# A change to a kernel

A Trainium2 kernel in Tile for eight cores. Each change is traced through the code before it is run; then its result is given, and at the end why.

## The inputs

From the reference program:

~~~python
D_MODEL = 1024
BATCH = 1
SEQ = 256
DEPTH = 2
DEC_BATCH = 1
DEC_SEQ = 2048
PAST_LEN = 256
GRID_W = 64
N_HEADS = 8
N_KV_HEADS = 2
HEAD_DIM = D_MODEL // 16
ATTN_W = N_HEADS * HEAD_DIM
KV_W = N_KV_HEADS * HEAD_DIM
CONV_W = D_MODEL // 4
POOL_W = D_MODEL // 4
POOL_WINDOWS = (2, 4, 8, 16)
POOL_GROUP = POOL_W // len(POOL_WINDOWS)
MIX_W = ATTN_W + CONV_W + POOL_W
SPLIT_SIZES = (ATTN_W, KV_W, KV_W, ATTN_W, CONV_W, CONV_W, CONV_W, CONV_W, POOL_W, POOL_W)
IN_W = sum(SPLIT_SIZES)
SPLIT_IDX = [int(i) for i in np.cumsum(SPLIT_SIZES)[:-1]]
CONV_K = 3
ROPE_THETA = 10000.0
Q_BLOCK = 128
EPS = 1e-6
kernel_name = "hybrid_dit_parallel_heads_step"
_drawn_inputs = setup_float32
def setup_float32(seed: int = 0) -> dict:
    key = jax.random.key(0)
    ks = jax.random.split(key, 20)
    f32 = jnp.float32
    nrm = lambda k, shape, s: jax.random.normal(k, shape, f32) * s
    return {
        "x_prompt": nrm(ks[0], (BATCH, SEQ, D_MODEL), 1.0),
        "x_sample": nrm(ks[1], (DEC_BATCH, DEC_SEQ, D_MODEL), 1.0),
        "cache_k": nrm(ks[2], (DEC_BATCH, DEPTH, PAST_LEN, N_KV_HEADS, HEAD_DIM), 1.0),
        "cache_v": nrm(ks[3], (DEC_BATCH, DEPTH, PAST_LEN, N_KV_HEADS, HEAD_DIM), 1.0),
        "c": nrm(ks[4], (DEC_BATCH, D_MODEL), 1.0),
        "c_ctx": nrm(ks[5], (D_MODEL,), 1.0),
        "norm_g": 1.0 + nrm(ks[6], (DEPTH, D_MODEL), 0.05),
        "w_ada": nrm(ks[7], (DEPTH, D_MODEL, 3 * D_MODEL), 0.5 * D_MODEL ** -0.5),
        "b_ada": nrm(ks[8], (DEPTH, 3 * D_MODEL), 0.02),
        "w_in": nrm(ks[9], (DEPTH, D_MODEL, IN_W), D_MODEL ** -0.5),
        "q_norm_g": 1.0 + nrm(ks[10], (DEPTH, HEAD_DIM), 0.05),
        "k_norm_g": 1.0 + nrm(ks[11], (DEPTH, HEAD_DIM), 0.05),
        "conv_w": nrm(ks[12], (DEPTH, CONV_K, CONV_W), CONV_K ** -0.5),
        "conv_b": nrm(ks[13], (DEPTH, CONV_W), 0.02),
        "pool_w": nrm(ks[14], (DEPTH, len(POOL_WINDOWS), POOL_GROUP, POOL_GROUP), POOL_GROUP ** -0.5),
        "pool_scale": 1.0 + nrm(ks[15], (DEPTH, POOL_W), 0.1),
        "w_out": nrm(ks[16], (DEPTH, MIX_W, D_MODEL), MIX_W ** -0.5),
        "final_g": 1.0 + nrm(ks[17], (D_MODEL,), 0.05),
    }
def setup_float32(seed=0):
    import zlib
    import numpy as np
    out = dict(_drawn_inputs(seed))
    spreads = {}
    factors = {'cache_k': 8.0, 'cache_v': 8.0, 'q_norm_g': 8.0, 'conv_b': 8.0, 'pool_scale': 4.511}
    for name, (base, spread) in spreads.items():
        noise = np.random.default_rng([zlib.crc32(name.encode()), seed]).standard_normal(out[name].shape)
        drawn = base * np.exp(spread * noise) if base else spread * noise
        out[name] = __import__('jax').numpy.asarray(drawn.astype(out[name].dtype))
    for name, factor in factors.items():
        out[name] = (out[name] * factor).astype(out[name].dtype)
    return out
def setup_inputs():
    return {k: jnp.asarray(v).astype(jnp.bfloat16) for k, v in setup_float32(0).items()}
~~~

## The kernel

This version passes the check below.

~~~python
import numpy as np
import ml_dtypes
from concourse import mybir
import concourse.bass as bass
ACT = mybir.ActivationFunctionType
ALU = mybir.AluOpType
AX = mybir.AxisListType
BF = mybir.dt.bfloat16
F32 = mybir.dt.float32
NC = 8
TS, TP = 256, 32
T = TS + TP
SM, PR = slice(TP, T), slice(0, TP)
SWAP = [i + 16 if i < 16 else i - 16 for i in range(32)]
SAFE = 60.0 * 8.0
EPS = 1e-6
GROUPS = [list(range(NC))]
CORES = ("core_a", "core_b", "hbm")
def input_shard_spec():
    return {
        "x_prompt": (None, CORES, None),
        "x_sample": (None, CORES, None),
        "w_ada": (None, None, CORES),
        "b_ada": (None, CORES),
    }
def _const_mats():
    ident = np.eye(128)
    ones = np.ones((128, 128))
    blk = np.kron(np.eye(2), np.ones((64, 64)))
    sel = np.zeros((128, 64))
    for h in range(4):
        for q in range(32):
            sel[h * 32 + q, (h // 2) * 32 + q] = 1.0
    return np.concatenate([ident, ones, blk, sel], axis=1).astype(ml_dtypes.bfloat16)
def _tables():
    n = 2048
    row = np.repeat(np.arange(n // 64), 64).astype(np.float32)
    col = np.tile(np.arange(64), n // 64).astype(np.float32)
    inv = 1.0 / (10000.0 ** (np.arange(0, 32, 2, dtype=np.float32) / 32))
    cs = np.zeros((128, 2, n), np.float32)
    for p in range(128):
        d = p % 64
        ang = (row if d < 32 else col) * inv[d % 16]
        cs[p, 0], cs[p, 1] = np.cos(ang), np.sin(ang) * (-1.0 if d % 32 < 16 else 1.0)
    cs = cs.reshape(128, 2, NC, TS).transpose(2, 0, 1, 3).reshape(NC * 128, 2 * TS)
    ic = np.zeros((NC, 128, 2, T), np.float32)
    for gi, win in enumerate((2, 4, 8, 16)):
        for nn, per, off in ((2048, TS, TP), (256, TP, 0)):
            t = np.arange(nn)
            lo = np.clip(t - win // 2, 0, nn - 1)
            hi = np.clip(t - win // 2 + win - 1, 0, nn - 1)
            iv = (1.0 / (hi - lo + 1)).astype(np.float32)
            for r in range(NC):
                ic[r, (gi % 2) * 64:(gi % 2) * 64 + 64, gi // 2, off:off + per] = iv[r * per:(r + 1) * per]
    return cs, ic.reshape(NC * 128, 2 * T)
def kernel(tc, ins, outs):
    nc = tc.nc
    o_yp, o_ys, o_nk, o_nv = outs
    mats_d = nc.inline_tensor(_const_mats(), name="k_mats")
    cs_np, ic_np = _tables()
    cs_d = nc.inline_tensor(cs_np, name="k_rope")
    ic_d = nc.inline_tensor(ic_np, name="k_icnt")
    def after(inst, dep, sync=False):
        kind = mybir.DependencyClass.Sync if sync else mybir.DependencyClass.NoSync
        tc.add_manual_dep(inst.ins, dep.ins.name, mybir.DependencyInfo(kind, mybir.DependencyReason.DATA),
                          reason="order")
    with (
        tc.sbuf_pool(name="cst", bufs=1) as cst,
        tc.sbuf_pool(name="wts", bufs=1) as wts,
        tc.sbuf_pool(name="lay", bufs=1) as lay,
        tc.sbuf_pool(name="wk", bufs=2) as wk,
        tc.psum_pool(name="pA", bufs=2) as pA,
        tc.psum_pool(name="pM", bufs=2) as pM,
        tc.psum_pool(name="pV", bufs=2) as pV,
    ):
        def psA(shape=(128, 2, 512), dt=F32):
            return pA.tile(list(shape), dt, name="psA", tag="A")
        def psM(shape=(128, 512), dt=F32):
            return pM.tile(list(shape), dt, name="psM", tag="M")
        def psV(shape=(128, 512), dt=F32):
            return pV.tile(list(shape), dt, name="psV", tag="V")
        nc.scalar.preload_act_table_set("natural_log_exp_and_others")
        cc2 = cst.tile([16, 128], BF, name="cc2")
        nc.sync.dma_start(out=cc2[0:8, :], in_=ins["c"].rearrange("o (b p) -> (o b) p", p=128))
        nc.scalar.dma_start(out=cc2[8:16, :], in_=ins["c_ctx"].rearrange("(b p) -> b p", p=128))
        mats = cst.tile([128, 448], BF, name="mats")
        nc.sync.dma_start(out=mats[:], in_=mats_d[:, :])
        wada = [wts.tile([128, 8, 384], BF, name="wada", tag="wada")]
        nc.scalar.dma_start(out=wada[0][:], in_=ins["w_ada"][0].rearrange("(k p) c -> p k c", p=128))
        xs = wts.tile([128, 2, 1024], BF, name="xs", tag="wY")
        nc.sync.dma_start(out=xs[:], in_=ins["x_sample"][0].rearrange("(b p) d -> p b d", p=128))
        xp = wts.tile([32, 1024], BF, name="xp", tag="w_out")
        nc.sync.dma_start(out=xp[:], in_=ins["x_prompt"][0])
        ident, ones, blk1, sel = mats[:, 0:128], mats[:, 128:256], mats[:, 256:384], mats[:, 384:448]
        vr = cst.tile([50, 128], BF, name="vr")
        for r0, n, ap in (
            (16, 6, ins["b_ada"].rearrange("l (b p) -> (l b) p", p=128)),
            (0, 16, ins["norm_g"].rearrange("l (b p) -> (l b) p", p=128)),
            (22, 12, ins["conv_w"].rearrange("l k (b p) -> (l k b) p", p=128)),
            (34, 4, ins["conv_b"].rearrange("l (b p) -> (l b) p", p=128)),
            (38, 4, ins["pool_scale"].rearrange("l (b p) -> (l b) p", p=128)),
            (42, 8, ins["final_g"].rearrange("(b p) -> b p", p=128)),
        ):
            nc.gpsimd.dma_start(out=vr[r0:r0 + n, :], in_=ap)
        vg = cst.tile([4, 64], BF, name="vg")
        nc.gpsimd.dma_start(out=vg[0:2, :], in_=ins["q_norm_g"][:, :])
        nc.gpsimd.dma_start(out=vg[2:4, :], in_=ins["k_norm_g"][:, :])
        pid = nc.partition_id()
        w_in = ins["w_in"]
        w_parts = {"kv": (512, 256), "q": (0, 512), "u": (2304, 256), "hc": (1280, 256), "cc": (1792, 256),
                   "za": (768, 512), "bc": (1536, 256), "zc": (2048, 256), "zp": (2560, 256)}
        w_place = {"u": ("wX", 0), "hc": ("wX", 256), "cc": ("wX", 512), "zp": ("wX", 768),
                   "za": ("wY", 0), "bc": ("wY", 512), "zc": ("wY", 768)}
        def load_w(l, W, big, names, gate=None):
            for nm in names:
                if nm == "out":
                    t = wts.tile([128, 8, 1024], BF, name="w_out", tag="w_out")
                    d = nc.sync.dma_start(out=t[:], in_=ins["w_out"][l].rearrange("(k p) c -> p k c", p=128))
                else:
                    c0, n = w_parts[nm]
                    tag, off = w_place.get(nm, (nm, 0))
                    if tag not in big:
                        size = 1024 if tag in ("wX", "wY") else n
                        big[tag] = wts.tile([128, 8, size], BF, name="w_" + tag, tag=tag)
                    t = big[tag][:, :, off:off + n]
                    d = nc.sync.dma_start(out=t, in_=w_in[l, :, c0:c0 + n].rearrange("(k p) c -> p k c", p=128))
                if gate is not None:
                    after(d, gate, sync=True)
                W[nm] = t
        eps_t = cst.tile([128, 1], F32, name="eps")
        nc.vector.memset(eps_t[:], EPS)
        pv = cst.tile([128, 54], F32, name="pv")
        ps = psM((128, 512), BF)
        nc.tensor.transpose(ps[:, 0:16], cc2[:, :], ident[0:16, 0:16])
        cf = cst.tile([128, 16], F32, name="cf")
        nc.vector.tensor_copy(cf[:], ps[:, 0:16])
        ec = cst.tile([128, 16], F32, name="ec")
        nc.scalar.activation(ec[:], cf[:], ACT.Exp, scale=-1.0)
        s2 = cst.tile([128, 16], F32, name="s2")
        nc.vector.tensor_scalar(ec[:], ec[:], 1.0, None, ALU.add)
        nc.vector.reciprocal(ec[:], ec[:])
        nc.vector.tensor_tensor(s2[:], cf[:], ec[:], ALU.mult)
        csil = cst.tile([128, 8, 2, 2], BF, name="csil")
        s2v = s2[:].rearrange("p (c b) -> p b c", c=2)
        nc.vector.tensor_copy(csil[:, :, 0, :], s2v)
        nc.vector.tensor_tensor(csil[:, :, 1, :], s2v, csil[:, :, 0, :], ALU.subtract)
        cwh = pv[:, 22:42]
        def params():
            ps = psM((128, 512), BF)
            nc.tensor.transpose(ps[:, 0:50], vr[:, :], ident[0:50, 0:50])
            nc.tensor.transpose(ps[0:64, 50:54], vg[:, :], ident[0:4, 0:4])
            nc.vector.tensor_copy(pv[:, 0:50], ps[:, 0:50])
            for hf in range(2):
                nc.vector.tensor_copy(pv[64 * hf:64 * hf + 64, 50:54], ps[0:64, 50:54])
        def modulation(l, first=False):
            ps = psM()
            for j in range(3):
                for k in range(8):
                    nc.tensor.matmul(ps[:, 4 * j:4 * j + 4], lhsT=wada[l][:, k, j * 128:(j + 1) * 128],
                                     rhs=csil[:, k, :, :].rearrange("p h c -> p (h c)"),
                                     start=(k == 0), stop=(k == 7))
            if first:
                params()
            pj = ps[:, 0:12].rearrange("p (j h c) -> p j h c", h=2, c=2)
            ml = cst.tile([128, 3, 2], F32, name=f"ml{l}")
            nc.vector.tensor_tensor(ml[:], pj[:, :, 0, :],
                                    pv[:, 16 + 3 * l:19 + 3 * l].unsqueeze(2).to_broadcast([128, 3, 2]), ALU.add)
            last = nc.vector.tensor_tensor(ml[:], pj[:, :, 1, :], ml[:], ALU.add)
            mod = cst.tile([128, 8, 6], F32, name=f"mod{l}")
            with tc.collective(replica_groups=GROUPS, shared_outs=[mod[:]], sems=1) as cc:
                (recv,) = cc.sems
                inc = cc.remote_dma_broadcast_einops(mod[:], ml[:].rearrange("p j c -> p (j c)"), remote_sem=recv,
                                                     repeat="R p f -> S p R f")
                cc.wait_inc(recv, inc, acquire=[mod[:]])
            m24 = mod[:].rearrange("p r (j c) -> p (r j) c", c=2)
            A = cst.tile([128, 8, 2], F32, name=f"A{l}")
            nc.vector.scalar_tensor_tensor(
                A[:], m24[:, 8:16, :], 1.0,
                pv[:, 8 * l:8 + 8 * l].unsqueeze(2).to_broadcast([128, 8, 2]), ALU.add, ALU.mult)
            return (A, m24[:, 0:8, :], m24[:, 16:24, :]), last
        m0, gate0 = modulation(0, first=True)
        mods = [m0]
        Ws, bigs = [{}, {}], [{}, {}]
        load_w(0, Ws[0], bigs[0], ["kv"])
        xT = cst.tile([128, 8, T], F32, name="xT")
        xps = []
        for hb in range(2):
            ps = psA((128, 4, 512), BF)
            for j in range(4):
                b = 4 * hb + j
                nc.tensor.transpose(ps[:, j, PR], xp[:, b * 128:(b + 1) * 128], ident[0:32, 0:32])
                for tb in range(2):
                    nc.tensor.transpose(ps[:, j, TP + tb * 128:TP + (tb + 1) * 128],
                                        xs[:, tb, b * 128:(b + 1) * 128], ident)
            nc.vector.tensor_copy(xT[:, 4 * hb:4 * hb + 4, :], ps[:, :, 0:T])
            xps.append(ps)
        KT = [[cst.tile([128, 18, 128], BF, name=f"KT{g}_{l}") for g in range(2)] for l in range(2)]
        VA = [cst.tile([128, 18, 2, 65], BF, name=f"VA_{l}") for l in range(2)]
        KP = [cst.tile([128, 8, TP], BF, name=f"KP_{l}") for l in range(2)]
        VP = [cst.tile([128, 8, TP], BF, name=f"VP_{l}") for l in range(2)]
        HG = [cst.tile([128, 10, 72], BF, name=f"HG_{l}") for l in range(2)]
        Q = [cst.tile([128, 4, TS], BF, name=f"Q{g}") for g in range(2)]
        QP = cst.tile([128, 4, TP], BF, name="QP")
        bdw = []
        def cache_loads(l, dep=None):
            kc = wk.tile([128, 2, 128], BF, name="kc")
            nc.gpsimd.memset(VA[l][:, 16:18, :, 64:65], 1.0)
            nc.gpsimd.memset(HG[l][:], 0.0)
            ds = [nc.sync.dma_start(out=kc[:], in_=ins["cache_k"][0, l].rearrange("(b p) g d -> p b (g d)", p=128))]
            for b in range(2):
                ds.append(nc.sync.dma_start(out=VA[l][:, 16 + b, :, 0:64],
                                            in_=ins["cache_v"][0, l, b * 128:(b + 1) * 128]))
            for d in ds:
                if dep is not None:
                    after(d, dep, sync=True)
            return kc
        def cache_tiles(l, kc):
            ps = psM((128, 512), BF)
            for b in range(2):
                nc.tensor.transpose(ps[:, b * 128:(b + 1) * 128], kc[:, b, :], ident)
            for g in range(2):
                for hf in range(2):
                    nc.vector.tensor_copy(KT[l][g][hf * 64:hf * 64 + 64, 16:18, :],
                                          ps[g * 64:g * 64 + 64, 0:256].rearrange("p (b k) -> p b k", b=2))
                nc.gpsimd.memset(KT[l][g][64:65, 16:18, :], -1.0)
        def pool_weights(l, dep):
            t = cst.tile([128, 2, 128], BF, name=f"bdw{l}")
            nc.gpsimd.memset(t[:], 0.0)
            for gi in range(4):
                p0 = (gi % 2) * 64
                after(nc.sync.dma_start(out=t[p0:p0 + 64, gi // 2, p0:p0 + 64], in_=ins["pool_w"][l, gi]), dep,
                      sync=True)
            bdw.append(t)
        kc0 = cache_loads(0)
        cs = cst.tile([128, 2, TS], F32, name="cs")
        nc.sync.dma_start(out=cs[:], in_=cs_d[bass.ds(pid * 128, 128), :].rearrange("p (a t) -> p a t", a=2))
        load_w(0, Ws[0], bigs[0], ["q"], gate0)
        load_w(0, Ws[0], bigs[0], ["u", "hc", "cc", "za"], gate0)
        def score_limit():
            ps = psM((128, 4, 64))
            for r in range(4):
                nc.tensor.matmul(ps[0:1, r, :], lhsT=ident[0:4, r:r + 1], rhs=vg[:, :], start=True, stop=True)
            gm = cst.tile([1, 4], F32, name="gm")
            nc.vector.tensor_reduce(gm[:], ps[0:1], AX.X, ALU.max, apply_absolute_value=True)
            nc.vector.tensor_tensor(lim[:], gm[:, 0:2], gm[:, 2:4], ALU.mult)
            nc.vector.tensor_scalar(lim[:], lim[:], 64.0, -SAFE, ALU.mult, ALU.add)
        lim = cst.tile([1, 2], F32, name="lim")
        def rstd(c0, c1, ps, sq_eng, src=None):
            n = c1 - c0
            for b in range(0, 8, 2):
                sq = wk.tile([128, 2, T], BF, name="sq")
                xv = xT[:, b:b + 2, c0:c1] if src is None else src[b // 4][:, b % 4:b % 4 + 2, c0:c1]
                if sq_eng is nc.scalar:
                    nc.scalar.activation(sq[:, :, 0:n], xv, ACT.Square)
                else:
                    sq_eng.tensor_tensor(sq[:, :, 0:n], xv, xv, ALU.mult)
                for j in range(2):
                    nc.tensor.matmul(ps[:, 0:n], lhsT=ones, rhs=sq[:, j, 0:n], start=(b + j == 0), stop=(b + j == 7))
            rs = wk.tile([128, T], F32, name="rs", bufs=1)
            nc.scalar.activation(rs[:, 0:n], ps[:, 0:n], ACT.Ln, scale=1.0 / 1024, bias=eps_t[:])
            nc.scalar.activation(rs[:, 0:n], rs[:, 0:n], ACT.Exp, scale=-0.5)
            return rs
        def silu(out, z, n, on_act):
            e = wk.tile([128, T], F32, name="esl")
            nc.scalar.activation(e[:, 0:n], z, ACT.Exp, scale=-1.0)
            if on_act:
                nc.scalar.activation(e[:, 0:n], e[:, 0:n], ACT.Ln, bias=1.0)
                nc.scalar.activation(e[:, 0:n], e[:, 0:n], ACT.Exp, scale=-1.0)
            else:
                nc.gpsimd.tensor_scalar(e[:, 0:n], e[:, 0:n], 1.0, None, ALU.add)
                nc.vector.reciprocal(e[:, 0:n], e[:, 0:n])
            nc.vector.tensor_tensor(out, z, e[:, 0:n], ALU.mult)
        CH = ((0, TP + 128), (TP + 128, T))
        class Layer:
            pass
        def make_layer(l):
            L = Layer()
            W = Ws[l]
            A, SH, GT = mods[l]
            st = {}
            def tiles():
                st["xn"] = lay.tile([128, 8, T], BF, name="xn")
                st["xlo"] = lay.tile([128, 8, TS], BF, name="xlo")
                st["mall"] = lay.tile([128, 2, 2, 4], BF, name="mall")
                st["VL"] = lay.tile([128, 2, 2, 65], BF, name="VL")
                st["KPl"] = lay.tile([128, 64], BF, name="KPl")
                nc.gpsimd.memset(st["VL"][:, :, :, 64:65], 1.0)
                st["KD"] = [[lay.tile([128, 128], BF, name=f"KD{g}{qb}") for g in range(2)] for qb in range(2)]
            def modulate(qb, rs, r0, xn_eng):
                xn = st["xn"]
                c0 = TP + qb * 128
                xm = wk.tile([128, 8, 128], F32, name="xm")
                for b in range(8):
                    nc.vector.scalar_tensor_tensor(xm[:, b], xT[:, b, c0:c0 + 128], A[:, b, 0:1],
                                                   rs[:, c0 - r0:c0 - r0 + 128], ALU.mult, ALU.mult)
                    if xn_eng is nc.scalar:
                        nc.scalar.activation(xn[:, b, c0:c0 + 128], xm[:, b], ACT.Identity, bias=SH[:, b, 0:1])
                    else:
                        xn_eng.tensor_scalar(xn[:, b, c0:c0 + 128], xm[:, b], SH[:, b, 0:1], None, ALU.add)
                return xm
            def low_part(qb, xm):
                c0 = TP + qb * 128
                for b in range(8):
                    nc.vector.scalar_tensor_tensor(st["xlo"][:, b, qb * 128:qb * 128 + 128], xm[:, b], SH[:, b, 0:1],
                                                   st["xn"][:, b, c0:c0 + 128], ALU.add, ALU.subtract)
            def modulate_prompt(rs):
                xq = wk.tile([128, 8, TP], F32, name="xq", bufs=1)
                G = nc.gpsimd
                G.tensor_tensor(xq[:], xT[:, :, PR], rs[:, PR].unsqueeze(1).to_broadcast([128, 8, TP]), ALU.mult)
                G.tensor_tensor(xq[:], xq[:], A[:, :, 1:2].to_broadcast([128, 8, TP]), ALU.mult)
                G.tensor_tensor(st["xn"][:, :, PR], xq[:], SH[:, :, 1:2].to_broadcast([128, 8, TP]), ALU.add)
            def group_mm(out, lhs, rhs, first, start, stop):
                i = nc.tensor.matmul(out, lhsT=lhs, rhs=rhs, start=start, stop=stop, skip_group_check=True)
                if first is not None:
                    after(i, first)
                return i
            def headnorm(src, ss, n, gcol):
                sq = wk.tile([128, 512], BF, name="hsq")
                nc.scalar.activation(sq[:, 0:n], src, ACT.Square)
                nc.tensor.matmul(ss, lhsT=blk1, rhs=sq[:, 0:n], start=True, stop=True)
                hr = wk.tile([128, 512], F32, name="hr")
                nc.scalar.activation(hr[:, 0:n], ss, ACT.Ln, scale=1.0 / 64, bias=eps_t[:])
                nc.scalar.activation(hr[:, 0:n], hr[:, 0:n], ACT.Exp, scale=-0.5)
                st["last_hn"] = nc.vector.scalar_tensor_tensor(hr[:, 0:n], src, gcol, hr[:, 0:n], ALU.mult, ALU.mult)
                return hr
            def rope(hn, m, qb):
                n = m * 128
                cv = cs[:, 0:1, qb * 128:(qb + 1) * 128].to_broadcast([128, m, 128])
                sv = cs[:, 1:2, qb * 128:(qb + 1) * 128].to_broadcast([128, m, 128])
                sh = wk.tile([128, 4, 128], F32, name="sh", bufs=1)
                nc.vector.stream_shuffle(sh[:, 0:m, :].rearrange("p m t -> p (m t)"), hn[:, 0:n], SWAP)
                t1 = wk.tile([128, 4, 128], F32, name="t1")
                nc.gpsimd.tensor_tensor(t1[:, 0:m, :], hn[:, 0:n].rearrange("p (m t) -> p m t", m=m), cv, ALU.mult)
                nc.vector.tensor_tensor(sh[:, 0:m, :], sh[:, 0:m, :], sv, ALU.mult)
                nc.vector.tensor_tensor(t1[:, 0:m, :], t1[:, 0:m, :], sh[:, 0:m, :], ALU.add)
                return t1
            gk, gq = pv[:, 52 + l:53 + l], pv[:, 50 + l:51 + l]
            def kv(qb, bank):
                xn, VL, KD = st["xn"], st["VL"], st["KD"][qb]
                s0 = TP + qb * 128
                pk, pvv = bank(), bank()
                for k in range(8):
                    nc.tensor.matmul(pk[:, 0:128], lhsT=W["kv"][:, k, 0:128], rhs=xn[:, k, s0:s0 + 128],
                                     start=(k == 0), stop=(k == 7))
                for k in range(8):
                    nc.tensor.matmul(pvv[:, 0:128], lhsT=xn[:, k, s0:s0 + 128], rhs=W["kv"][:, k, 128:256],
                                     start=(k == 0), stop=(k == 7))
                nc.vector.tensor_copy(VL[:, qb, :, 0:64], pvv[:, 0:128].rearrange("p (g d) -> p g d", g=2))
                hn = headnorm(pk[:, 0:128], pk[:, 128:256], 128, gk)
                t1 = rope(hn, 1, qb)
                for g in range(2):
                    nc.scalar.copy(KD[g][64:128, :], t1[g * 64:g * 64 + 64, 0, :])
                    last = nc.vector.tensor_copy(KD[g][0:64, :], t1[g * 64:g * 64 + 64, 0, :])
                    nc.gpsimd.memset(KD[g][64:65, :], -1.0)
                return last
            def kv_prompt(bank):
                xn, KPl = st["xn"], st["KPl"]
                pk, pvp = bank(), bank()
                for k in range(8):
                    nc.tensor.matmul(pk[:, 0:TP], lhsT=W["kv"][:, k, 0:128], rhs=xn[:, k, PR],
                                     start=(k == 0), stop=(k == 7))
                for k in range(8):
                    nc.tensor.matmul(pvp[:, 0:TP], lhsT=W["kv"][:, k, 128:256], rhs=xn[:, k, PR],
                                     start=(k == 0), stop=(k == 7))
                nc.vector.tensor_copy(KPl[:, 32:64], pvp[:, 0:TP])
                hn = headnorm(pk[:, 0:TP], pk[:, 128:128 + TP], TP, gk)
                nc.vector.tensor_copy(KPl[:, 0:32], hn[:, 0:TP])
            def send(pairs):
                dsts = [d for d, _ in pairs]
                with tc.collective(replica_groups=GROUPS, shared_outs=dsts, sems=1) as cc:
                    (recv,) = cc.sems
                    inc = 0
                    for d, s in pairs:
                        inc += cc.remote_dma_broadcast_einops(d, s, remote_sem=recv, repeat="R p f -> S p R f")
                    cc.wait_inc(recv, inc, acquire=dsts)
            def exchange(halves):
                pairs = []
                for qb in halves:
                    r8 = slice(8 * qb, 8 * qb + 8)
                    for g in range(2):
                        pairs.append((KT[l][g][:, r8, :], st["KD"][qb][g][:]))
                    pairs.append((VA[l][:, r8, :, :].rearrange("p r g e -> p r (g e)"),
                                  st["VL"][:, qb].rearrange("p g e -> p (g e)")))
                send(pairs)
            def query(qb, bank):
                xn, xlo = st["xn"], st["xlo"]
                q0 = qb * 128
                pq, ss = bank(), bank()
                first = None
                for s in range(4):
                    for k in range(8):
                        i = group_mm(pq[:, s * 128:(s + 1) * 128], W["q"][:, k, s * 128:(s + 1) * 128],
                                     xn[:, k, TP + q0:TP + q0 + 128], first, first is None, False)
                        first = first or i
                    for k in range(8):
                        group_mm(pq[:, s * 128:(s + 1) * 128], W["q"][:, k, s * 128:(s + 1) * 128],
                                 xlo[:, k, q0:q0 + 128], first, False, k == 7)
                hn = headnorm(pq[:], ss[:], 512, gq)
                st["hn_inst"] = st["last_hn"]
                t1 = rope(hn, 4, qb)
                for g in range(2):
                    for par in range(2):
                        f = slice(64 * par, 64 * par + 64)
                        hi, lo = Q[g][0:64, par::2, q0:q0 + 128], Q[g][64:128, par::2, q0:q0 + 128]
                        nc.scalar.copy(hi, t1[f, 2 * g:2 * g + 2, :])
                        nc.vector.tensor_tensor(lo, t1[f, 2 * g:2 * g + 2, :], hi, ALU.subtract)
            def query_prompt(bank):
                xn = st["xn"]
                pq = bank()
                for s in range(4):
                    for k in range(8):
                        nc.tensor.matmul(pq[:, s * TP:(s + 1) * TP], lhsT=W["q"][:, k, s * 128:(s + 1) * 128],
                                         rhs=xn[:, k, PR], start=(k == 0), stop=(k == 7))
                hn = headnorm(pq[:, 0:128], pq[:, 128:256], 128, gq)
                hv = hn[:, 0:128].rearrange("p (s t) -> p s t", s=4)
                for g in range(2):
                    for par in range(2):
                        nc.gpsimd.tensor_copy(QP[64 * g:64 * g + 64, par::2, :],
                                              hv[64 * par:64 * par + 64, 2 * g:2 * g + 2, :])
            def set_max(qb, g, mb, bank):
                mr = bank()
                for h in range(4):
                    nc.tensor.matmul(mr[64:65, h * 128:(h + 1) * 128], lhsT=mb[:, h:h + 1], rhs=ident,
                                     start=True, stop=True)
                nc.vector.tensor_copy(Q[g][64:65, :, qb * 128:(qb + 1) * 128],
                                      mr[64:65, :].rearrange("p (h q) -> p h q", h=4))
            def cache_max(qb, bank):
                mall = st["mall"]
                for g in range(2):
                    for hp in range(2):
                        sp = bank()
                        for h in range(2):
                            nc.tensor.matmul(sp[:, h * 256:h * 256 + 256],
                                             lhsT=Q[g][0:64, 2 * hp + h, qb * 128:(qb + 1) * 128],
                                             rhs=KT[l][g][0:64, 16:18, :].rearrange("p b k -> p (b k)"),
                                             start=True, stop=True)
                        nc.vector.tensor_reduce(mall[:, qb, g, 2 * hp:2 * hp + 2],
                                                sp[:].rearrange("p (b k) -> p b k", b=2), AX.X, ALU.max)
                for g in range(2):
                    set_max(qb, g, mall[:, qb, g, :], bank)
            def check(bank):
                mn = lay.tile([128, 1], BF, name="mn")
                nc.vector.tensor_reduce(mn[:], st["mall"][:].rearrange("p a g h -> p (a g h)"), AX.X, ALU.min)
                pf = bank()
                nc.tensor.matmul(pf[0:1, 0:128], lhsT=mn[:], rhs=ident, start=True, stop=True)
                mf = lay.tile([1, 1], F32, name="mf")
                nc.vector.tensor_reduce(mf[:], pf[0:1, 0:128], AX.X, ALU.min)
                flag = lay.tile([1, 1], mybir.dt.int32, name="flag")
                nc.vector.tensor_tensor(flag[:], mf[:], lim[:, l:l + 1], ALU.is_lt)
                st["flag"] = flag
            def fallback():
                fv = nc.values_load(st["flag"][:], min_val=0, max_val=1)
                with tc.If(fv > 0):
                    for qb in range(2):
                        for g in range(2):
                            mp = wk.tile([128, 4, 3], F32, name="mp", bufs=1)
                            for h in range(4):
                                for ci, (b0, n) in enumerate(((0, 8), (8, 8), (16, 2))):
                                    sp = psA()
                                    for s in range((n + 3) // 4):
                                        m = min(4, n - 4 * s)
                                        nc.tensor.matmul(
                                            sp[:, s, 0:m * 128], lhsT=Q[g][0:64, h, qb * 128:(qb + 1) * 128],
                                            rhs=KT[l][g][0:64, b0 + 4 * s:b0 + 4 * s + m, :].rearrange(
                                                "p b k -> p (b k)"), start=True, stop=True)
                                    nc.vector.tensor_reduce(mp[:, h, ci:ci + 1], sp[:] if n == 8 else sp[:, 0, 0:256],
                                                            AX.XY if n == 8 else AX.X, ALU.max)
                            mb = wk.tile([128, 4], BF, name="mb", bufs=1)
                            nc.vector.tensor_reduce(mb[:], mp[:], AX.X, ALU.max)
                            set_max(qb, g, mb, psM)
            def proj(out, w, b, c0, c1):
                xn = st["xn"]
                for k in range(8):
                    nc.tensor.matmul(out, lhsT=W[w][:, k, b * 128:(b + 1) * 128], rhs=xn[:, k, c0:c1],
                                     start=(k == 0), stop=(k == 7))
            def halo_tiles():
                st["ue"] = lay.tile([128, 2, 320], BF, name="ue")
                st["ce"] = lay.tile([128, 2, 292], BF, name="ce")
                st["hsb"] = lay.tile([128, 2, T], BF, name="hsb")
            def uhc(c0, c1):
                ue, ce, hsb = st["ue"], st["ce"], st["hsb"]
                s0 = max(c0, TP)
                for b in range(2):
                    pu = psM()
                    proj(pu[:, 0:c1 - c0], "u", b, c0, c1)
                    nc.scalar.copy(ue[:, b, 8 + s0 - TP:8 + c1 - TP], pu[:, s0 - c0:c1 - c0])
                    if c0 == 0:
                        nc.scalar.copy(ue[:, b, 280:312], pu[:, PR])
                for b in range(2):
                    ph = psM()
                    proj(ph[:, 0:c1 - c0], "hc", b, c0, c1)
                    nc.scalar.copy(hsb[:, b, c0:c1], ph[:, 0:c1 - c0])
                    pc = psM()
                    proj(pc[:, 0:c1 - c0], "cc", b, c0, c1)
                    nc.vector.tensor_tensor(ce[:, b, 1 + s0 - TP:1 + c1 - TP], pc[:, s0 - c0:c1 - c0],
                                            hsb[:, b, s0:c1], ALU.mult)
                    if c0 == 0:
                        nc.vector.tensor_tensor(ce[:, b, 259:291], pc[:, PR], hsb[:, b, PR], ALU.mult)
            def halos():
                ue, ce = st["ue"], st["ce"]
                HL = lay.tile([128, 4, 18], BF, name="HL")
                for kind, (uc, cc_) in enumerate(((8, 1), (256, 256), (280, 259), (304, 290))):
                    nc.gpsimd.tensor_copy(HL[:, kind, 0:16].rearrange("p (b e) -> p b e", b=2), ue[:, :, uc:uc + 8])
                    nc.gpsimd.tensor_copy(HL[:, kind, 16:18].rearrange("p (b e) -> p b e", b=2),
                                          ce[:, :, cc_:cc_ + 1])
                send([(HG[l][:, 1:9, :], HL[:].rearrange("p k e -> p (k e)")),
                      (KP[l][:], st["KPl"][:, 0:32]), (VP[l][:], st["KPl"][:, 32:64])])
            def gate_tile(w, nb):
                st["s" + w] = lay.tile([128, nb, T], BF, name="s" + w)
            def gate(w, nb, c0, c1):
                for b in range(nb):
                    pz = psM()
                    proj(pz[:, 0:c1 - c0], w, b, c0, c1)
                    silu(st["s" + w][:, b, c0:c1], pz[:, 0:c1 - c0], c1 - c0, w == "za")
            def mix_tile():
                st["mix"] = lay.tile([128, 8, T], BF, name="mix")
            def unit(qb, g):
                mix = st["mix"]
                qs = slice(qb * 128, (qb + 1) * 128)
                ms = slice(TP + qb * 128, TP + (qb + 1) * 128)
                po = psV((128, 4, 65))
                first = None
                order = [16, 17] + list(range(16))
                for jp in range(9):
                    s_ps = psA()
                    js = order[2 * jp:2 * jp + 2]
                    for s, j in enumerate(js):
                        nc.tensor.matmul(s_ps[:, s, :], lhsT=KT[l][g][:, j, :], rhs=Q[g][:, :, qs],
                                         start=True, stop=True)
                    pt = wk.tile([128, 2, 512], BF, name="pt", bufs=4)
                    nc.scalar.activation(pt[:], s_ps[:], ACT.Exp, scale=0.125)
                    for s, j in enumerate(js):
                        for h in range(4):
                            i = group_mm(po[:, h, :], pt[:, s, h * 128:(h + 1) * 128], VA[l][:, j, g, :], first,
                                         first is None, jp == 8 and s == 1)
                            first = first or i
                rl = wk.tile([128, 4], F32, name="rl")
                nc.vector.reciprocal(rl[:], po[:, :, 64])
                on = wk.tile([128, 4, 64], BF, name="on")
                nc.vector.tensor_tensor(on[:], po[:, :, 0:64], rl[:].unsqueeze(2).to_broadcast([128, 4, 64]),
                                        ALU.mult)
                ot = psV((128, 2, 128), BF)
                for b in range(2):
                    nc.tensor.transpose(ot[:, b, :], on[:, 2 * b:2 * b + 2, :].rearrange("p h d -> p (h d)"), ident)
                nc.vector.tensor_tensor(mix[:, 2 * g:2 * g + 2, ms], ot[:], st["sza"][:, 2 * g:2 * g + 2, ms], ALU.mult)
            def conv():
                ue, ce, mix, szc = st["ue"], st["ce"], st["mix"], st["szc"]
                for slot, kind, ucol, ccol in ((0, 1, 0, 0), (2, 0, 264, 257), (0, 3, 272, 258), (2, 2, 312, 291)):
                    srcv = HG[l][:, bass.ds(pid + slot, 1), kind * 18:(kind + 1) * 18]
                    nc.vector.tensor_copy(ue[:, :, ucol:ucol + 8],
                                          srcv[:, 0, 0:16].rearrange("p (b e) -> p b e", b=2))
                    nc.vector.tensor_copy(ce[:, :, ccol:ccol + 1],
                                          srcv[:, 0, 16:18].rearrange("p (b e) -> p b e", b=2))
                cv = lay.tile([128, 2, 290], BF, name="cv")
                for b in range(2):
                    w = [cwh[:, l * 6 + k * 2 + b:l * 6 + k * 2 + b + 1] for k in range(3)]
                    cb = cwh[:, 12 + l * 2 + b:13 + l * 2 + b]
                    nc.vector.tensor_scalar(cv[:, b, :], ce[:, b, 1:291], w[1], cb, ALU.mult, ALU.add)
                    nc.vector.scalar_tensor_tensor(cv[:, b, :], ce[:, b, 0:290], w[0], cv[:, b, :], ALU.mult, ALU.add)
                    nc.vector.scalar_tensor_tensor(cv[:, b, :], ce[:, b, 2:292], w[2], cv[:, b, :], ALU.mult, ALU.add)
                    pb = psM()
                    proj(pb[:, 0:T], "bc", b, 0, T)
                    for lo, hi, clo in ((TP, T, 0), (0, TP, 258)):
                        tb_ = wk.tile([128, TS], BF, name="cvb")
                        n = hi - lo
                        nc.vector.tensor_tensor(tb_[:, 0:n], pb[:, lo:hi], cv[:, b, clo:clo + n], ALU.mult)
                        nc.gpsimd.tensor_tensor(mix[:, 4 + b, lo:hi], tb_[:, 0:n], szc[:, b, lo:hi], ALU.mult)
            def pool():
                ue, mix, szp = st["ue"], st["mix"], st["szp"]
                dd = lay.tile([128, 2, T], BF, name="dd")
                sA = lay.tile([128, 2, 320], F32, name="sA")
                sB = lay.tile([128, 2, 320], F32, name="sB")
                G = nc.gpsimd
                G.tensor_tensor(sA[:, :, 0:319], ue[:, :, 0:319], ue[:, :, 1:320], ALU.add)
                G.tensor_tensor(sB[:, :, 0:317], sA[:, :, 0:317], sA[:, :, 2:319], ALU.add)
                wsum = lay.tile([128, 2, T], F32, name="wsum")
                def put(p0, b, src, half):
                    for lo, n, c0 in ((TP, TS, 8), (0, TP, 280)):
                        G.tensor_tensor(wsum[p0:p0 + 64, b, lo:lo + n], src[p0:p0 + 64, b, c0 - half:c0 - half + n],
                                        ic[p0:p0 + 64, b, lo:lo + n], ALU.mult)
                put(0, 0, sA, 1)
                put(64, 0, sB, 2)
                G.tensor_tensor(sA[:, 1, 0:313], sB[:, 1, 0:313], sB[:, 1, 4:317], ALU.add)
                put(0, 1, sA, 4)
                G.tensor_tensor(sB[:, 1, 0:305], sA[:, 1, 0:305], sA[:, 1, 8:313], ALU.add)
                put(64, 1, sB, 8)
                for lo, n, c0 in ((TP, TS, 8), (0, TP, 280)):
                    G.tensor_tensor(dd[:, :, lo:lo + n], wsum[:, :, lo:lo + n], ue[:, :, c0:c0 + n], ALU.subtract)
                for b in range(2):
                    pp = psM()
                    nc.tensor.matmul(pp[:, 0:T], lhsT=bdw[l][:, b, :], rhs=dd[:, b, :], start=True, stop=True)
                    nc.vector.scalar_tensor_tensor(mix[:, 6 + b, :], pp[:, 0:T],
                                                   cwh[:, 16 + l * 2 + b:17 + l * 2 + b], szp[:, b, :],
                                                   ALU.mult, ALU.mult)
            def prompt():
                mix, sza = st["mix"], st["sza"]
                kvps = psM((128, 4, 128), BF)
                for a in range(2):
                    for b in range(2):
                        nc.tensor.transpose(kvps[:, 2 * a + b, :],
                                            (KP, VP)[a][l][:, 4 * b:4 * b + 4, :].rearrange("p r q -> p (r q)"), ident)
                kvt = lay.tile([128, 4, 128], BF, name="kvt")
                nc.vector.tensor_copy(kvt[:], kvps[:])
                nc.sync.dma_start(out=o_nk[0, l].rearrange("(b p) g d -> p b (g d)", p=128), in_=kvt[:, 0:2, :])
                nc.sync.dma_start(out=o_nv[0, l].rearrange("(b p) g d -> p b (g d)", p=128), in_=kvt[:, 2:4, :])
                for g in range(2):
                    r = slice(64 * g, 64 * g + 64)
                    sp = psM((128, 256))
                    nc.tensor.matmul(sp[:], lhsT=QP[r, :, :].rearrange("p h q -> p (h q)"), rhs=KP[l][r, :, :],
                                     start=True, stop=True)
                    nm = wk.tile([128, 1], F32, name="nm")
                    nc.vector.tensor_reduce(nm[:], sp[:], AX.X, ALU.max)
                    nc.vector.tensor_scalar(nm[:], nm[:], -0.125, None, ALU.mult)
                    pp_ = wk.tile([128, 256], BF, name="ppr")
                    lsum = wk.tile([128, 1], F32, name="lsum")
                    nc.scalar.activation(pp_[:], sp[:], ACT.Exp, scale=0.125, bias=nm[:], accum_out=lsum[:])
                    tp = psM((128, 2, 128), BF)
                    for b in range(2):
                        nc.tensor.transpose(tp[:, b, :], pp_[:, b * 128:(b + 1) * 128], ident)
                    pts = wk.tile([128, 2, 128], BF, name="pts")
                    nc.vector.tensor_copy(pts[:], tp[:])
                    op = psM((128, 64))
                    for b in range(2):
                        nc.tensor.matmul(op[:], lhsT=pts[:, b, :], rhs=kvt[:, 2 + b, g * 64:(g + 1) * 64],
                                         start=(b == 0), stop=(b == 1))
                    rl = wk.tile([128, 1], F32, name="rlp")
                    nc.vector.reciprocal(rl[:], lsum[:])
                    o2 = wk.tile([128, 128], BF, name="o2")
                    nc.gpsimd.memset(o2[:], 0.0)
                    for h in range(4):
                        nc.vector.tensor_scalar(o2[h * 32:(h + 1) * 32, (h % 2) * 64:(h % 2) * 64 + 64],
                                                op[h * 32:(h + 1) * 32, :], rl[h * 32:(h + 1) * 32, :], None,
                                                ALU.mult)
                    oc = psM((128, 64))
                    nc.tensor.matmul(oc[:], lhsT=o2[:], rhs=sel, start=True, stop=True)
                    nc.vector.tensor_tensor(mix[:, 2 * g:2 * g + 2, PR], oc[:].rearrange("p (b q) -> p b q", b=2),
                                            sza[:, 2 * g:2 * g + 2, PR], ALU.mult)
            def outproj_a():
                mix = st["mix"]
                c0, c1 = CH[0]
                for b in range(8):
                    py = psM()
                    for k in range(8):
                        nc.tensor.matmul(py[:, c0:c1], lhsT=W["out"][:, k, b * 128:(b + 1) * 128],
                                         rhs=mix[:, k, c0:c1], start=(k == 0), stop=(k == 7))
                    nc.vector.scalar_tensor_tensor(xT[:, b, TP:c1], py[:, TP:c1], GT[:, b, 0:1], xT[:, b, TP:c1],
                                                   ALU.mult, ALU.add)
                    nc.vector.scalar_tensor_tensor(xT[:, b, PR], py[:, PR], GT[:, b, 1:2], xT[:, b, PR],
                                                   ALU.mult, ALU.add)
            def outproj_b(banks):
                mix = st["mix"]
                c0, c1 = CH[1]
                firsts = [None, None]
                ks = (0, 1, 4, 5, 6, 7, 2, 3)
                for part in (ks[:6], ks[6:]):
                    for b in range(8):
                        for k in part:
                            o = banks[b // 4][:, (b % 4) * 128:(b % 4) * 128 + 128]
                            i = group_mm(o, W["out"][:, k, b * 128:(b + 1) * 128], mix[:, k, c0:c1], firsts[b // 4],
                                         firsts[b // 4] is None, k == 3)
                            firsts[b // 4] = firsts[b // 4] or i
                for b in range(8):
                    nc.vector.scalar_tensor_tensor(xT[:, b, c0:c1], banks[b // 4][:, (b % 4) * 128:(b % 4) * 128 + 128],
                                                   GT[:, b, 0:1], xT[:, b, c0:c1], ALU.mult, ALU.add)
            for k_, f in list(locals().items()):
                if callable(f) or k_ == "st":
                    setattr(L, k_, f)
            return L
        def final(tb, bank, sq_eng):
            c0, c1 = CH[tb]
            s0 = max(c0, TP)
            rs = rstd(c0, c1, bank(), sq_eng)
            yT = lay.tile([128, 8, 128], BF, name="yT", tag="xn")
            yTp = lay.tile([128, 8, TP], BF, name="yTp")
            for b in range(8):
                nc.vector.scalar_tensor_tensor(yT[:, b, :], xT[:, b, s0:c1], pv[:, 42 + b:43 + b],
                                               rs[:, s0 - c0:c1 - c0], ALU.mult, ALU.mult)
                if tb == 0:
                    nc.vector.scalar_tensor_tensor(yTp[:, b, :], xT[:, b, PR], pv[:, 42 + b:43 + b], rs[:, PR],
                                                   ALU.mult, ALU.mult)
            ps = bank((128, 8, 128), BF)
            for b in range(8):
                nc.tensor.transpose(ps[:, b, :], yT[:, b, :], ident)
            yt = lay.tile([128, 1280 if tb == 0 else 1024], BF, name=f"yt{tb}", tag=("sA", "sB")[tb])
            nc.vector.tensor_copy(yt[:, 0:1024], ps[:].rearrange("p b c -> p (b c)"))
            yg = wts.tile([128, 8, 1024], BF, name=f"yg{tb}", tag=("wX", "wY")[tb])
            dsts, srcs = [yg[:]], [yt[:, 0:1024]]
            if tb == 0:
                ps2 = bank((128, 2, 128), BF)
                for hb in range(2):
                    nc.tensor.transpose(ps2[:, hb, :], yTp[:, 4 * hb:4 * hb + 4, :].rearrange("p b t -> p (b t)"),
                                        ident)
                nc.vector.tensor_copy(yt[:, 1024:1280], ps2[:].rearrange("p b c -> p (b c)"))
                ygp = lay.tile([128, 8, 256], BF, name="ygp", tag="xlo")
                dsts.append(ygp[:])
                srcs.append(yt[:, 1024:1280])
            with tc.collective(replica_groups=GROUPS, shared_outs=dsts, sems=1) as cc:
                (recv,) = cc.sems
                inc = 0
                for d, s in zip(dsts, srcs):
                    inc += cc.remote_dma_broadcast_einops(d, s, remote_sem=recv, repeat="R p f -> S p R f")
                cc.wait_inc(recv, inc, acquire=dsts)
            nc.sync.dma_start(out=o_ys[0].rearrange("(r b p) d -> b p r d", r=8, b=2)[tb], in_=yg[:])
            if tb == 0:
                dst = o_yp[0].rearrange("(r t) (hb b c) -> b t r hb c", r=8, hb=2, b=4)
                for b in range(4):
                    for hb in range(2):
                        nc.sync.dma_start(out=dst[b][:, :, hb, :],
                                          in_=ygp[b * 32:(b + 1) * 32, :, hb * 128:(hb + 1) * 128])
        def two(t):
            it = iter((t[:, 0, :], t[:, 1, :]))
            return lambda: next(it)
        def bankA():
            return psA()[:, 0, :]
        L0 = make_layer(0)
        L0.tiles()
        rs0 = rstd(0, T, psV(), nc.scalar, xps)
        xmA = L0.modulate(0, rs0, 0, nc.scalar)
        L0.kv(0, psV)
        xmB = L0.modulate(1, rs0, 0, nc.scalar)
        L0.kv(1, psV)
        L0.exchange((0, 1))
        L0.low_part(0, xmA)
        L0.low_part(1, xmB)
        cache_tiles(0, kc0)
        L0.query(0, two(psA()))
        gq0 = L0.st["hn_inst"]
        L0.query(1, two(psA()))
        L0.cache_max(0, bankA)
        L0.cache_max(1, bankA)
        score_limit()
        L0.check(psV)
        load_w(0, Ws[0], bigs[0], ["zc", "bc", "zp"], gq0)
        def gated(out, in_, dep):
            after(nc.sync.dma_start(out=out, in_=in_), dep, sync=True)
        ic = cst.tile([128, 2, T], F32, name="ic")
        gated(ic[:], ic_d[bass.ds(pid * 128, 128), :].rearrange("p (a t) -> p a t", a=2), gq0)
        pool_weights(0, gq0)
        wada.append(wts.tile([128, 8, 384], BF, name="wada", tag="wada"))
        gated(wada[1][:], ins["w_ada"][1].rearrange("(k p) c -> p k c", p=128), gq0)
        load_w(0, Ws[0], bigs[0], ["out"], gq0)
        kc1 = cache_loads(1, gq0)
        pool_weights(1, gq0)
        L0.modulate_prompt(rs0)
        L0.kv_prompt(psM)
        L0.halo_tiles()
        L0.uhc(0, T)
        L0.halos()
        L0.gate_tile("za", 4)
        L0.gate("za", 4, 0, T)
        L0.query_prompt(psM)
        def branches(L):
            L.gate_tile("zc", 2)
            L.gate_tile("zp", 2)
            L.gate("zc", 2, 0, T)
            L.conv()
            L.gate("zp", 2, 0, T)
            L.pool()
        L0.mix_tile()
        branches(L0)
        m1, _ = modulation(1)
        mods.append(m1)
        cache_tiles(1, kc1)
        L0.fallback()
        load_w(1, Ws[1], bigs[1], ["kv", "q", "u", "hc", "cc", "za", "bc", "zc", "zp"])
        L1 = make_layer(1)
        L0.unit(0, 0)
        L0.unit(0, 1)
        L0.prompt()
        L0.unit(1, 0)
        L0.unit(1, 1)
        L0.outproj_a()
        L1.tiles()
        rs1 = rstd(*CH[0], psM(), nc.gpsimd)
        xmA = L1.modulate(0, rs1, 0, nc.gpsimd)
        L1.kv(0, psM)
        L1.exchange((0,))
        L1.low_part(0, xmA)
        L1.query(0, psM)
        L1.cache_max(0, psM)
        L1.modulate_prompt(rs1)
        L1.kv_prompt(psM)
        ob = psA()
        L0.outproj_b((ob[:, 0, :], ob[:, 1, :]))
        rs2 = rstd(*CH[1], psV(), nc.scalar)
        xmB = L1.modulate(1, rs2, CH[1][0], nc.scalar)
        L1.kv(1, psV)
        L1.exchange((1,))
        L1.low_part(1, xmB)
        L1.query(1, two(psA()))
        gq1 = L1.st["hn_inst"]
        L1.cache_max(1, bankA)
        L1.check(psV)
        load_w(1, Ws[1], bigs[1], ["out"], gq1)
        L1.halo_tiles()
        L1.gate_tile("za", 4)
        L1.uhc(*CH[0])
        L1.gate("za", 4, *CH[0])
        L1.uhc(*CH[1])
        L1.halos()
        L1.gate("za", 4, *CH[1])
        L1.query_prompt(psM)
        L1.fallback()
        L1.mix_tile()
        L1.unit(0, 0)
        L1.unit(0, 1)
        branches(L1)
        L1.prompt()
        L1.unit(1, 0)
        L1.unit(1, 1)
        L1.outproj_a()
        final(0, psM, nc.gpsimd)
        ob = psA()
        L1.outproj_b((ob[:, 0, :], ob[:, 1, :]))
        final(1, psV, nc.scalar)
~~~

## The check

Each version is built for the chip and then run in the instruction-level simulator with its race detector on. The run must end, and the outputs must be finite and agree with the reference within bounds. A version can fail by a data race, a semaphore race, a deadlock, NaN or inf, wrong values, a read of memory that it has not written, or a refusal by the build. The simulator fills memory that was never written with NaN and refuses most reads of bytes that still belong to an earlier tile. Tile gives a tile its slot at its first write; tiles of one tag take their slots in the order in which the code first writes them, while other ready work may be reordered; a deadlock over slots is found when the kernel is built.

## Change 1, to the kernel above

~~~diff
--- before.py
+++ after.py
@@ -746,27 +746,27 @@
         L0.halo_tiles()
         L0.uhc(0, T)
         L0.halos()
-        L0.gate_tile("za", 4)
-        L0.gate("za", 4, 0, T)
         L0.query_prompt(psM)
+        L0.fallback()
         def branches(L):
+            L.gate("za", 4, 0, T)
             L.gate_tile("zc", 2)
             L.gate_tile("zp", 2)
             L.gate("zc", 2, 0, T)
             L.conv()
             L.gate("zp", 2, 0, T)
             L.pool()
+        load_w(1, Ws[1], bigs[1], ["kv", "q", "u", "hc", "cc", "za", "bc", "zc", "zp"])
         L0.mix_tile()
+        L0.gate_tile("za", 4)
+        L0.unit(0, 0)
+        L0.unit(0, 1)
         branches(L0)
+        L0.prompt()
         m1, _ = modulation(1)
         mods.append(m1)
         cache_tiles(1, kc1)
-        L0.fallback()
-        load_w(1, Ws[1], bigs[1], ["kv", "q", "u", "hc", "cc", "za", "bc", "zc", "zp"])
         L1 = make_layer(1)
-        L0.unit(0, 0)
-        L0.unit(0, 1)
-        L0.prompt()
         L0.unit(1, 0)
         L0.unit(1, 1)
         L0.outproj_a()
@@ -793,15 +793,13 @@
         L1.check(psV)
         load_w(1, Ws[1], bigs[1], ["out"], gq1)
         L1.halo_tiles()
-        L1.gate_tile("za", 4)
         L1.uhc(*CH[0])
-        L1.gate("za", 4, *CH[0])
         L1.uhc(*CH[1])
         L1.halos()
-        L1.gate("za", 4, *CH[1])
         L1.query_prompt(psM)
         L1.fallback()
         L1.mix_tile()
+        L1.gate_tile("za", 4)
         L1.unit(0, 0)
         L1.unit(0, 1)
         branches(L1)
~~~

### Trace

1. Hunks.
 - Hunk 1, first part: `L0.gate_tile("za", 4)` and `L0.gate("za", 4, 0, T)` leave the place after `L0.halos()`. `L0.fallback()` moves to just after `L0.query_prompt(psM)`. `branches` gains `L.gate("za", 4, 0, T)`. Buffers: `sza`, tag `sza`, [128, 4, 288] BF in `lay` (bufs=1), and PSUM tag `M`.
 - Hunk 1, second part: `load_w(1, ...)` moves ahead of `branches(L0)`. Tags `kv`, `q`, `wX`, `wY` in `wts` (bufs=1).
 - Hunk 1, third part: `L0.unit(0, 0)` and `L0.unit(0, 1)` move ahead of `branches(L0)`, `L0.prompt()` to just after it. `gate_tile("za")` now follows `mix_tile()`.
 - Hunk 2: the three L1 `za` gate lines go. `L1.gate_tile("za", 4)` now follows `L1.mix_tile()`, and the gate runs inside `branches(L1)`, after two units.

2. Does `L0.fallback()` read anything not yet produced? It reads `st["flag"]` from `L0.check(psV)`, `Q` from both `L0.query` calls, and `KT[0]` blocks 0–17 from `exchange((0, 1))` and `cache_tiles(0, kc0)`. All are traced earlier. Its write is `Q[g][64:65]`, before any unit reads Q. The move is sound, and the condition block still precedes all four L0 units.

3. Does the early `load_w(1, ...)` overwrite layer 0 weights still needed?
 - Old `wX` holds u, hc, cc, zp; old `wY` holds za, bc, zc. After the moved load, layer 0 still reads `W["za"]`, `W["zc"]`, `W["bc"]` and `W["zp"]` in `branches(L0)`.
 - `big[tag] = wts.tile(...)` makes a new tile for layer 1, since `bigs[1]` is empty. Its slot comes at the first DMA write, and the old tile's release depends on all accessors, the later-traced gates included. So the DMAs wait; no bytes are lost.

4. Can that wait close a cycle?
 - The `kv` and `q` slots free after `kv_prompt` and `query_prompt`, both earlier. `wX` waits for `gate("zp")`, `wY` for `gate("za")`, `gate("zc")` and the `bc` projection of `conv`.
 - Those need `xn`, `ue`, `ce`, `HG[0]`, and layer 0 weights loaded already. None needs a layer 1 weight. The stores of `o_nk` and `o_nv` in `prompt` come later on `nc.sync`, but no release of `wX` or `wY` depends on them.
 - Other ready work may pass an instruction that waits for a slot, so no cycle appears from the weights themselves. How the builder places the blocked DMAs on the queue is not printed.

5. Who writes `sza` before the moved units read it?
 - `gate_tile` is only `st["s" + w] = lay.tile([128, nb, T], BF, name="s" + w)`: it names a tile and writes nothing.
 - The only writer is `silu(st["s" + w][:, b, c0:c1], ...)`, whose last line is `nc.vector.tensor_tensor(out, z, e[:, 0:n], ALU.mult)`.
 - Trace order for L0 is now: `gate_tile("za", 4)`, `unit(0, 0)`, `unit(0, 1)`, `branches(L0)`, whose first line is the gate.

6. What does a unit read? Its closing line is `nc.vector.tensor_tensor(mix[:, 2 * g:2 * g + 2, ms], ot[:], st["sza"][:, 2 * g:2 * g + 2, ms], ALU.mult)`.
 - `unit(0, 0)`: qb=0, g=0, so `sza[:, 0:2, 32:160]`. `unit(0, 1)`: `sza[:, 2:4, 32:160]`. No instruction traced earlier has written either range.
 - Could reordering put the gate first? Dependencies follow trace order: the gate's write to the same elements is a write after a read and must wait for the unit. So nothing supplies the data, and the read meets a tile with no written bytes, in fact with no slot given yet.
 - `unit(1, 0)` and `unit(1, 1)`, and `prompt()`, come after `branches(L0)` and read written gates.

7. Does L1 repeat it? `L1.gate_tile("za", 4)` names a new tile; `L1.unit(0, 0)` and `L1.unit(0, 1)` read it ahead of the gate in `branches(L1)`. The same fault returns. The old full-row gate replaces `CH[0]` and `CH[1]` pieces, 288 fp32 columns in one 2 KiB bank, which fits.

8. Remaining places. `mix` is created before its first write in the unit. `prompt` needs `QP`, `KP[0]`, `VP[0]`, all traced before. `cache_tiles(1, kc1)` writes layer 1 tiles only and precedes every L1 read of them.

9. Weighing. The read of `sza` before its write is certain on every schedule, since the trace gives the read no producer. Because the slot comes only at the first write, the builder might instead report the read and the slot as a stuck pair; that, like the weight-slot wait, ranks second. The forecast is a read of memory never written, met at `unit(0, 0)` of layer 0.

Verdict before the run: it reads memory that it has not written, or goes out of bounds (chance of passing: 3 in 100).

### Result

The version read memory that it had not written, or went out of bounds.

~~~text
concourse.bass_interp.WorkerFailure: Worker process crashed during simulation: 1 (exit code 1), 2 (exit code 1), 3 (exit code 1), 4 (exit code 1), 6 (exit code 1), 7 (exit code 1), 8 (exit code 1)
Worker 1 raised RuntimeError: Attempt to read data for sbuf tensor sza_1109 (id: 109) accessed memory that's uninitialized
(The other workers' errors are in this exception's `raised`, and on stderr.)
~~~

## Trying a fix

Steps 5, 6 and 7 found it: `sza_1109` is the `st["sza"]` tile that a unit reads before the gate in `branches` writes it. A repair must write all of `sza` before `unit(0, 0)`, in both layers, so the gate goes directly after each `gate_tile`.

~~~diff
--- before.py
+++ after.py
@@ -750,5 +750,4 @@
         L0.fallback()
         def branches(L):
-            L.gate("za", 4, 0, T)
             L.gate_tile("zc", 2)
             L.gate_tile("zp", 2)
@@ -760,4 +759,5 @@
         L0.mix_tile()
         L0.gate_tile("za", 4)
+        L0.gate("za", 4, 0, T)
         L0.unit(0, 0)
         L0.unit(0, 1)
@@ -801,4 +801,5 @@
         L1.mix_tile()
         L1.gate_tile("za", 4)
+        L1.gate("za", 4, 0, T)
         L1.unit(0, 0)
         L1.unit(0, 1)
~~~

Each gate now writes columns 0 to 287 of all four `sza` blocks before the units and `prompt` read them. No tile grows, and 288 fp32 columns fit one bank. The main risk is the layer 1 `load_w`, still traced ahead of layer 0's last reads of `wX` and `wY`: its DMAs wait for those slots. Those reads need nothing from the loads, so no cycle is visible, and passing is likely. Chance of passing: 80 in 100.

The patched version passed the check.

The run confirms that the patched version passes with the early `load_w(1, ...)`, the early units and the early `fallback` in place; it was not run on a chip. The two gate lines and the cut in `branches` were tested together, not singly. The patch cures the fault. It gives up tracing the `za` gate behind the first two units of each layer. The sentence that a repair must write all of `sza` before `unit(0, 0)` asks too much: that unit reads only `sza[:, 0:2, 32:160]`, and only in its closing multiply. By the code, the gate could also stand inside the first unit, anywhere before that multiply.

## Why change 1 failed

The rule is that dependencies follow trace order: outside a run-time loop, a write traced after a read of the same bytes can only be ordered behind it, never supply it. The message gives the tile but not the instruction; the first unit's multiply is the likely one. In the passing kernel `L0.gate("za", 4, 0, T)` stood before every L0 unit, and L1's two `gate` calls before its units.

The result on a chip would be wrong too: by the code the multiply would take whatever bytes the slot held, giving a wrong `mix` for the first query block (not run).

The trace in hindsight. The forecast of the failure's kind and tile was right; the message does not confirm the layer and unit that step 9 named. Steps 5 and 6 decided it, and both hold, the two ranges in step 6 included. Step 7's L1 repeat agrees with the code, though the run stopped without showing it.

Step 4 left the placing of blocked weight DMAs open, and step 9 ranked a build deadlock second. The result settles that this version was built and reached simulation. The early `load_w(1, ...)` also stands in the patched version, which passed, so it is no second fault under this check.

To carry over. When a producer or a consumer of a tile is moved, find for each read the instructions that write the bytes it reads, not the line that names the tile, and check that they are traced before that read.
